# A change to a kernel

A Trainium2 kernel in Tile. Each change is traced through the code before it is run; then its result is given, and at the end why.

## The inputs

From the reference program:

~~~python
D_MODEL = 1024
BATCH = 1
SEQ = 256
DEPTH = 2
GRID_W = 64
CTX_LEN = 256
MIX_WIDTH = D_MODEL
F_WIDTH = D_MODEL // 4
F_GROUPS = 4
F_GROUP_DIM = F_WIDTH // F_GROUPS
ATT_WIDTH = D_MODEL // 2
ATT_HEADS = 4
V_DIM = ATT_WIDTH // ATT_HEADS
QK_DIM = V_DIM // 2
ATT_SCALE = QK_DIM ** -0.5
Q_BLOCK = 128
ROPE_HALF = QK_DIM // 2
ROPE_FREQS = ROPE_HALF // 2
ROPE_BASE = 10000.0
LRU_WIDTH = D_MODEL // 4
LRU_BLOCKS = 4
LRU_BLOCK_DIM = LRU_WIDTH // LRU_BLOCKS
LRU_C = 8.0
CONV_W = 4
CONV_LEFT = (CONV_W - 1) // 2
Q_OFF = F_WIDTH
K_OFF = Q_OFF + ATT_HEADS * 2 * QK_DIM
V_OFF = K_OFF + ATT_HEADS * 2 * QK_DIM
Y_OFF = V_OFF + ATT_WIDTH
R_OFF = Y_OFF + LRU_WIDTH
IN_WIDTH = R_OFF + LRU_WIDTH
N_GROUPS = 4
EXPERTS_PER_GROUP = 8
N_EXPERTS = N_GROUPS * EXPERTS_PER_GROUP
TOP_K = 2
D_EXPERT = D_MODEL // 2
MOE_BLOCK = 256
N_MOD = 6
EPS = 1e-6
kernel_name = 'hybrid_fourier_diffattn_rglru_hmoe_dit'
~~~

The reference program's inputs, by name, type and shape:

~~~text
x: float32 [1, 256, 1024]
c: float32 [1, 1024]
ctx: float32 [1, 256, 1024]
c_ctx: float32 [1024]
w_mod: float32 [2, 1024, 6144]
b_mod: float32 [2, 6144]
norm1_g: float32 [2, 1024]
norm2_g: float32 [2, 1024]
w_in: float32 [2, 1024, 2304]
q_norm_g: float32 [2, 64]
k_norm_g: float32 [2, 64]
lambda_q1: float32 [2, 64]
lambda_k1: float32 [2, 64]
lambda_q2: float32 [2, 64]
lambda_k2: float32 [2, 64]
subln_g: float32 [2, 128]
conv_w: float32 [2, 4, 256]
conv_b: float32 [2, 256]
gate_a_w: float32 [2, 2, 4, 64, 64]
gate_a_b: float32 [2, 2, 256]
gate_x_w: float32 [2, 2, 4, 64, 64]
gate_x_b: float32 [2, 2, 256]
lru_lambda: float32 [2, 2, 256]
w_out: float32 [2, 1024, 1024]
w_group: float32 [2, 1024, 4]
b_group: float32 [2, 4]
w_router: float32 [2, 1024, 32]
b_router: float32 [2, 32]
w1: float32 [2, 32, 1024, 512]
w3: float32 [2, 32, 1024, 512]
w2: float32 [2, 32, 512, 1024]
~~~

## The kernel

This version passes the check below. Parts that the changes do not touch are left out, as marked.

~~~python
import math
from contextlib import ExitStack, nullcontext
import concourse.bass as bass
import concourse.tile as tile
from concourse import mybir
from concourse._compat import with_exitstack
FT = mybir.dt.float32
FR = mybir.dt.float32r
BF = mybir.dt.bfloat16
I32 = mybir.dt.int32
AF = mybir.ActivationFunctionType
OP = mybir.AluOpType
AX = mybir.AxisListType
ET = mybir.EngineType
D = 1024
LAYERS = 2
NE = 32
EPS = 1e-6
CAP = 64
N_S = 18
N_W = 12
IDENT, SELCOL, UTRI, ONES, IOTA, T32, T4, THR, NEGH, ENDA = (
    0, 128, 224, 352, 480, 544, 576, 580, 587, 619)
DFTD, CT, ST, COS, SIN, ENDB = 0, 256, 768, 1280, 1408, 1536
# ... lines 25 to 51 left out
):
    nc = tc.nc
    dbg = dbg or {}
    V, A, G, PE, SP = nc.vector, nc.scalar, nc.gpsimd, nc.tensor, nc.sync
    pp = ctx.enter_context(tc.tile_pool(name="persist", bufs=1))
    sp = ctx.enter_context(tc.tile_pool(name="slots", bufs=N_S))
    wp = ctx.enter_context(tc.tile_pool(name="work", bufs=N_W))
    tp = ctx.enter_context(tc.tile_pool(name="tiny", bufs=1))
    qp = ctx.enter_context(tc.tile_pool(name="psum", bufs=8, space=bass.MemoryType.PSUM))
    dp = ctx.enter_context(tc.tile_pool(name="dram", bufs=1, space=bass.MemoryType.DRAM))
    def S(dt=FT):
        return sp.tile([128, 2048], dt, name="s", tag="s")
    def W(dt=FT):
        return wp.tile([128, 512], dt, name="w", tag="w")
    def PS():
        return qp.tile([128, 512], FT, name="ps", tag="ps")
    def tiny(shape, tag, bufs=2, dt=FT):
        return tp.tile(shape, dt, name=tag, tag=tag, bufs=bufs)
    def f(ap):
        return ap.bitcast(FT)
    def v3(ap, b):
        return ap.rearrange("p (a b) -> p a b", b=b)
    def mm(o, l, r, start, stop):
        PE.matmul(o, l, r, start=start, stop=stop)
    def tap(name, ap):
        if name in dbg:
            G.dma_start(dbg[name], ap)
    xres = pp.tile([128, 4, D], FT, name="xres")
    ca = pp.tile([128, ENDA], FT, name="ca")
    ch = W()[:, 0:128]
    cv = pp.tile([128, CV_END], FT, name="cv")
# ... lines 83 to 89 left out
    def cvs(a, n):
        return cv[:, a:a + n]
    def rpow(o, a, n):
        G.tensor_tensor(out=o, in0=a, in1=negh[:, 0:n], op=OP.pow)
# ... lines 94 to 96 left out
    def issue(n):
        while state["issued"] < min(n, len(stream)):
            key, src, kk = stream[state["issued"]]
            t = S()
            dst = t[:, 0:2048].rearrange("p (k f) -> p k f", k=kk)
            for i, one in enumerate(src if isinstance(src, list) else [src]):
                SP.dma_start(dst[:, i * one.shape[1]:(i + 1) * one.shape[1]], one)
            loaded[key] = t
            state["issued"] += 1
    def take(key):
        while key not in loaded:
            issue(state["issued"] + 1)
        t = loaded.pop(key)
        state["used"] += 1
        return t
    def ahead(n):
        issue(min(state["used"] + n, state["lim"]))
    def kp(ap):
        return ap.rearrange("(k p) f -> p k f", p=128)
    def s_mod(l, n):
        for h in range(2):
            stream.append((("mod", l, n, h), kp(w_mod[l, h * 512:(h + 1) * 512, n * 512:(n + 1) * 512]), 4))
    def s_in(l, a, n, name, hs=(0, 1)):
        if n == 512:
            for h in hs:
                stream.append((("in", l, name, h), kp(w_in[l, h * 512:(h + 1) * 512, a:a + 512]), 4))
        else:
            stream.append((("in", l, name, 0), kp(w_in[l, :, a:a + n]), 8))
    def s_out(l):
        for c in range(2):
            cs = slice(c * 512, (c + 1) * 512)
            stream.append((("out", l, c, 0), [kp(w_out[l, 0:256, cs]), kp(w_out[l, 768:1024, cs])], 4))
            stream.append((("out", l, c, 1), kp(w_out[l, 256:768, cs]), 4))
    def s_exp(l, e):
        for h in range(2):
            stream.append((("w1", l, e, h), kp(w1[l, e, h * 512:(h + 1) * 512, :]), 4))
            stream.append((("w3", l, e, h), kp(w3[l, e, h * 512:(h + 1) * 512, :]), 4))
        for h in range(2):
            stream.append((("w2", l, e, h), kp(w2[l, e, h * 256:(h + 1) * 256, :]), 2))
# ... lines 136 to 165 left out
    bm = pp.tile([128, 512], FT, name="bm")
    A.dma_start(bm, b_rows)
    ps = PS()
    PE.transpose(ps[:, 0:CV_END], ch[0:CV_END, :], ident[0:CV_END, 0:CV_END])
    V.tensor_copy(cv, ps[:, 0:CV_END])
    utri = pp.tile([128, 128], BF, name="utri")
    ones = pp.tile([128, 128], BF, name="ones")
    V.tensor_copy(utri, ca[:, UTRI:UTRI + 128])
    V.tensor_copy(ones, ca[:, ONES:ONES + 128])
    self = pp.tile([128, 3], FR, name="self")
    V.tensor_copy(self[:, 0:2], ca[:, SELCOL:SELCOL + 2])
    V.tensor_copy(self[:, 2:3], ca[:, ONES:ONES + 1])
    cond = pp.tile([128, 8, 32], FT, name="cond")
    V.memset(cond, 0.0)
    A.activation(cond[:, :, 0:2].rearrange("p k c -> p c k"), cvs(CV_C, 16).rearrange("p (c k) -> p c k", c=2), AF.Silu)
    hb = pp.tile([128, 16], FT, name="hb")
    sp4 = pp.tile([128, 8], FT, name="sp4")
    lam = pp.tile([128, 2], FT, name="lam")
    subg = pp.tile([128, 2], FT, name="subg")
    def small_terms():
        V.tensor_scalar(hb, cvs(CV_GA, 16), 0.5, None, op0=OP.mult)
# ... lines 187 to 191 left out
        V.tensor_tensor(out=lb, in0=la, in1=lam8, op=OP.min)
        A.activation(lb, lb, AF.Exp)
        V.tensor_scalar(lc, lb, 2.0, None, op0=OP.add)
# ... lines 195 to 203 left out
        V.tensor_scalar(la, la, 0.0, 4.0, op0=OP.max, op1=OP.mult)
        V.scalar_tensor_tensor(sp4, pol, 8.0, la, op0=OP.mult, op1=OP.add)
# ... lines 206 to 210 left out
        V.reduce_sum(ls, lprv, axis=AX.X)
# ... lines 212 to 219 left out
    ab1 = [pp.tile([128, 2, 8, 2], FT, name=f"ab1_{l}") for l in range(LAYERS)]
    mrow = dp.tile([4, D], FT, name="mrow")
    bc = {}
    def bcast(pb, col, parts):
        for j, e in enumerate(parts):
            mm(pb, self[:, col:col + 1].to_broadcast([128, 128]), e, j == 0, j == 1)
    def mod_chunk(l, n):
        t = [take(("mod", l, n, 0)), take(("mod", l, n, 1))]
        ps = PS()
# ... lines 229 to 252 left out
        def rows():
            e = W(FR), W(FR)
            A.copy(e[0], acc)
            V.tensor_sub(e[1], acc, f(e[0]))
            pb = PS()
            bcast(pb, 2, e)
            V.tensor_add(acc, pb, bm)
            mod_store(l, n, acc)
        return rows
    def mod_store(l, n, t):
        r = l * 8 + n - 4
        A.dma_start(mrow[(n - 4) // 2:(n - 4) // 2 + 1, (n % 2) * 512:(n % 2 + 1) * 512], t[r:r + 1, :])
# ... lines 265 to 293 left out
    def load_n2(l):
        n2[l] = [W(), W()]
        for h in range(2):
            A.dma_start(n2[l][h], norm2_g[l:l + 1, h * 512:(h + 1) * 512].to_broadcast([128, 512]))
    def mod_evac(l, which, h, dst, src):
        if which == 2:
            if l not in n2:
                load_n2(l)
            V.scalar_tensor_tensor(dst, src, 1.0, n2[l][h], op0=OP.add, op1=OP.mult)
        else:
            A.copy(dst, src)
    def mod_reload(l):
        load_n2(l)
        for which in range(4):
            if which % 2 == 0:
                both = S()
            t = both[:, (which % 2) * D:(which % 2 + 1) * D]
            bc[which] = t
            A.dma_start(t, mrow[which:which + 1, :].to_broadcast([128, D]))
            if which == 2:
                for h in range(2):
                    V.scalar_tensor_tensor(t[:, h * 512:(h + 1) * 512], t[:, h * 512:(h + 1) * 512], 1.0, n2[l][h],
                                           op0=OP.add, op1=OP.mult)
    def pairs_of(fl):
        st = []
        def go(i):
            if st:
                st.pop()()
            if i < len(fl):
                st.append((mod_chunk if fl[i][0] else mod_chunk_v)(*fl[i][1:]))
        return go
    def rstd_of(tts, tag):
        ss = tiny([128, 4], tag + "s", 2)
        rs = tiny([128, 4], tag + "r", 2)
        return ss, rs
    def stats(tt, junk, ss, rs):
        A.activation(junk, xres[:, tt], AF.Square, accum_out=ss[:, tt:tt + 1])
        G.tensor_scalar(ss[:, tt:tt + 1], ss[:, tt:tt + 1], 1.0 / D, EPS, op0=OP.mult, op1=OP.add)
        rpow(rs[:, tt:tt + 1], ss[:, tt:tt + 1], 1)
    def norm1(l):
        xn = [S(), S()]
        ss, rs = rstd_of(4, "n1")
        for tt in range(4):
            o = xn[tt // 2][:, (tt % 2) * D:(tt % 2 + 1) * D]
            stats(tt, o, ss, rs)
            V.tensor_scalar(o, xres[:, tt], rs[:, tt:tt + 1], None, op0=OP.mult)
        return xn
    def xpose(xn, d):
        ps = PS()
        for tt in range(4):
            a = (tt % 2) * D + d * 128
            PE.transpose(ps[:, tt * 128:(tt + 1) * 128], xn[tt // 2][:, a:a + 128], ident)
        return ps
    def hmake(l, src, d, hh, hl):
        t = W()
        for c in range(2):
            cs = slice((1 - c) * 256, (2 - c) * 256)
            A.activation(t[:, cs], src[:, cs], AF.Identity, bias=ab1[l][:, 0, d, c:c + 1], scale=ab1[l][:, 1, d, c:c + 1])
        o = slice((d % 4) * 512, (d % 4 + 1) * 512)
        V.tensor_copy(hh[d // 4][:, o], t)
        V.tensor_sub(hl[d // 4][:, o], t, f(hh[d // 4][:, o]))
    def split(src, n=512):
        wh, wl = W(FR), W(FR)
        A.copy(wh[:, 0:n], src)
        G.tensor_sub(wl[:, 0:n], src, f(wh[:, 0:n]))
        return wh, wl
    def win(l, name, n, hh, hl, outs):
        per = 4 if n == 512 else 8
        t, ws = [None], {}
# ... lines 363 to 393 left out
    def mixer(l):
# ... lines 395 to 397 left out
        nt = len(qts)
# ... lines 399 to 449 left out
        def conv(h):
            u = pr[h].rearrange("p (s t) -> p s t", s=2)
            o = xr[:, h * 512:(h + 1) * 512].rearrange("p (s t) -> p s t", s=2)
            cw = CV_CW + 8 * l + h
            V.tensor_scalar(o, u, cvs(cw + 2, 1), cvs(CV_CB + 2 * l + h, 1), op0=OP.mult, op1=OP.add)
            V.scalar_tensor_tensor(o[:, :, 1:], u[:, :, :-1], cvs(cw, 1), o[:, :, 1:], op0=OP.mult, op1=OP.add)
            V.scalar_tensor_tensor(o[:, :, :-1], u[:, :, 1:], cvs(cw + 4, 1), o[:, :, :-1], op0=OP.mult, op1=OP.add)
            V.scalar_tensor_tensor(o[:, :, :-2], u[:, :, 2:], cvs(cw + 6, 1), o[:, :, :-2], op0=OP.mult, op1=OP.add)
        def gelu(h):
            yo = yg[:, h * 512:(h + 1) * 512]
            y2 = W()
            A.activation(y2[:, tok], py[h][:, tok], AF.Square)
            V.tensor_scalar(y2[:, tok], y2[:, tok], 0.044715, 1.0, op0=OP.mult, op1=OP.add)
            V.tensor_mul(y2[:, tok], y2[:, tok], py[h][:, tok])
            A.activation(y2[:, tok], y2[:, tok], AF.Tanh, scale=math.sqrt(2.0 / math.pi))
            V.scalar_tensor_tensor(yo[:, tok], y2[:, tok], 1.0, py[h][:, tok], op0=OP.add, op1=OP.mult)
        def rope_tables(i):
            for j in range(2):
                V.tensor_mul(cg[:, i, j], cb[:, COS + j * 64:COS + (j + 1) * 64], qkg[:, i])
                gsw = qkg[:, i].rearrange("p (h s e) -> p h s e", h=2, s=2)
                sn = cb[:, SIN + j * 64:SIN + (j + 1) * 64].rearrange("p (h s e) -> p h s e", h=2, s=2)
                so = sg[:, i, j].rearrange("p (h s e) -> p h s e", h=2, s=2)
                for s in range(2):
                    V.tensor_mul(so[:, :, s], sn[:, :, s], gsw[:, :, 1 - s])
# ... lines 474 to 498 left out
        def lru_scale(h):
            s1, s2, _ = lru[h]
            A.activation(s2[:, 0:1024], s2[:, 0:1024], AF.Sqrt)
            V.scalar_tensor_tensor(s1[:, 1024:2048], s2[:, 0:1024], 0.5, s1[:, 1024:2048], op0=OP.mult, op1=OP.mult)
# ... lines 503 to 540 left out
        def qk_transpose(i, tt, o):
            pt = PS()
            for h in range(4):
                PE.transpose(pt[:, h * 128:(h + 1) * 128], o[:, h * 128:(h + 1) * 128], ident)
            if i == 1:
                A.copy(v3(kt, 512)[:, :, tt * 128:(tt + 1) * 128], v3(pt, 128))
            else:
                for m in range(2):
                    r = slice(64 * m, 64 * m + 64)
                    (A.copy if m else V.tensor_copy)(v3(qz[m], 512)[r, :, tt * 128:(tt + 1) * 128], v3(pt, 128)[r])
# ... lines 551 to 600 left out
        mixh, mixl = [S(FR), S(FR)], [S(FR), S(FR)]
        zz = S()
        def four_a(tt):
            pz = PS()
            for j in range(2):
                mm(pz[:, j * 256:(j + 1) * 256], uf[j][:, tt * 128:(tt + 1) * 128], cb[:, DFTD:DFTD + 256], True, True)
            A.copy(zz[:, tt * 512:(tt + 1) * 512], pz)
# ... lines 608 to 640 left out
        def att_mix(qt, h, nk, pp_, rr, ir):
            cc = tiny([128, 2], "cc", 4)
            V.reciprocal(cc, rr)
            V.tensor_copy(ir[:, h:h + 1], cc[:, 0:1])
            V.scalar_tensor_tensor(cc[:, 1:2], cc[:, 1:2], lam[:, l:l + 1], rr[:, 0:1], op0=OP.mult, op1=OP.mult)
            V.scalar_tensor_tensor(pp_[0][:, 0:nk], pp_[1][:, 0:nk], cc[:, 1:2], pp_[0][:, 0:nk], op0=OP.mult, op1=OP.add)
        def att_t(nk, pp_):
            pt = PS()
            for t in range(nk // 128):
                PE.transpose(pt[:, t * 128:(t + 1) * 128], pp_[0][:, t * 128:(t + 1) * 128], ident)
            A.copy(pp_[1][:, 0:nk], pt[:, 0:nk])
        def att_av(h, nk, pp_, po):
            n = nk // 128
            for t in range(n):
                mm(po[:, h * 128:(h + 1) * 128], pp_[1][:, t * 128:(t + 1) * 128],
                   vt[:, t * 512 + h * 128:t * 512 + (h + 1) * 128], t == 0, t == n - 1)
        def att_norm(po, ir):
            sq = W()
            A.activation(sq, po, AF.Square)
            ss = tiny([128, 4], "as", 2)
            V.reduce_sum(ss, v3(sq, 128), axis=AX.X)
            G.tensor_tensor(out=ss, in0=ss, in1=ir, op=OP.mult)
            G.tensor_tensor(out=ss, in0=ss, in1=ir, op=OP.mult)
            G.tensor_scalar(ss, ss, 1.0 / 128, EPS, op0=OP.mult, op1=OP.add)
            fs = tiny([128, 4], "af", 2)
            rpow(fs, ss, 4)
            G.tensor_tensor(out=fs, in0=fs, in1=ir, op=OP.mult)
            V.tensor_tensor(out=v3(sq, 128), in0=v3(po, 128), in1=fs[:, :, None].to_broadcast([128, 4, 128]), op=OP.mult)
            return sq
        def att_out(qt, sq):
            pt = PS()
            for h in range(4):
                PE.transpose(pt[:, h * 128:(h + 1) * 128], sq[:, h * 128:(h + 1) * 128], ident)
            t = W()
            A.activation(t, pt, AF.Identity, scale=subg[:, l:l + 1])
            tap(f"att{l}{qt}", t)
            oh = v3(mixh[0], 512)[:, :, qt * 128:(qt + 1) * 128]
            ol = v3(mixl[0], 512)[:, :, qt * 128:(qt + 1) * 128]
            V.tensor_copy(oh, v3(t, 128))
            G.tensor_sub(ol, v3(t, 128), f(oh))
        fill = []
        for h in range(2):
            fill += [lambda h=h, d=d: lru_gates(h, d) for d in range(2)]
            fill += [lambda h=h: lru_scale(h), lambda h=h: lru_scan(h)]
        fill = [lambda tt=tt: four_a(tt) for tt in qts] + [lambda j=j: four_b(j) for j in range(2)] + fill
        mods = []
        if l == 0:
            gm = pairs_of(plan["att"])
            mods = [lambda i=i: (gm(i), ahead(LOOK_MIX)) for i in range(len(plan["att"]) + 1)]
        seq = [(qt, h) for qt in qts for h in range(4)]
        po, ir, pend, outs = {}, {}, None, None
        ns = len(seq) + 2
        nf, nm = len(fill), len(mods)
        for i in range(ns):
            if i < len(seq):
                qt, h = seq[i]
                if h == 0:
                    po[qt] = PS()
                    ir[qt] = tiny([128, 4], "ir", 3)
                nk, pp_, rr = att_scores(qt, h)
            if pend is not None:
                att_t(*pend[2:4])
            if i < len(seq):
                att_mix(qt, h, nk, pp_, rr, ir[qt])
            if outs is not None:
                att_out(*outs)
                outs = None
            while nf - len(fill) < (i + 1) * nf / ns and fill:
                fill.pop(0)()
            while nm - len(mods) < (i + 1) * nm / ns and mods:
                mods.pop(0)()
            if pend is not None:
                q_, h_ = pend[0:2]
                att_av(h_, *pend[2:4], po[q_])
                if h_ == 3:
                    outs = (q_, att_norm(po[q_], ir[q_]))
            pend = (qt, h, nk, pp_) if i < len(seq) else None
        if l:
            mod_reload(l)
        return mixh, mixl
    def proj_prep(l, mixh, mixl):
        tts = (2, 3) if l == LAYERS - 1 else (0, 1, 2, 3)
        nt = len(tts)
        r = {"tts": tts, "nt": nt}
        wg = W()
        G.memset(wg[:, 288:352], 0.0)
        A.dma_start(wg[:, 0:288].rearrange("p (k f) -> p k f", f=36), kp(w_gr[l]))
        bg = tiny([128, 36], "bg", 1)
        A.dma_start(bg, b_gr[l:l + 1].to_broadcast([128, 36]))
        raw = [[take(("out", l, c, b)) for b in range(2)] for c in range(2)]
        s1h, s1l = [S(FR), S(FR)], [S(FR), S(FR)]
        ss = tiny([128, 4, 2], "n2s", 2)
        rs = tiny([128, 4], "n2r", 2)
        def square(i, c):
            j = W()
            A.activation(j, xres[:, tts[i], c * 512:(c + 1) * 512], AF.Square, accum_out=ss[:, i, c:c + 1])
        def gsl(i, c):
            a = (D if tts[i] < 2 else 0) + c * 512
            return slice(a, a + 512)
        def prods(p, i, kk, wh, wl):
            a = slice(kk % 4 * 512 + tts[i] * 128, kk % 4 * 512 + (tts[i] + 1) * 128)
            b = 1 - kk // 4
            mm(p, mixh[b][:, a], wh, kk == 0, False)
            mm(p, mixl[b][:, a], wh, False, False)
            mm(p, mixh[b][:, a], wl, False, kk == 7)
        def src(c, kk):
            return raw[c][kk // 4][:, kk % 4 * 512:(kk % 4 + 1) * 512]
        ws = {}
        pw = [PS() for _ in range(nt)]
        for kk in range(8):
            for j in range(kk, min(kk + 3, 8)):
                if j not in ws:
                    ws[j] = split(src(0, j))
            o = slice(kk % 4 * 512, (kk % 4 + 1) * 512)
            A.copy(s1h[kk // 4][:, o], src(1, kk))
            V.tensor_sub(s1l[kk // 4][:, o], src(1, kk), f(s1h[kk // 4][:, o]))
            wh, wl = ws.pop(kk)
            for i in range(nt):
                prods(pw[i], i, kk, wh, wl)
        for i, tt in enumerate(tts):
            t_ = W()
            V.tensor_tensor(out=t_, in0=pw[i], in1=bc[0][:, gsl(i, 0)], op=OP.mult)
            G.tensor_add(xres[:, tt, 0:512], xres[:, tt, 0:512], t_)
            square(i, 0)
        hh = [S(FR) for _ in range(nt // 2)]
        hl = [S(FR) for _ in range(nt // 2)]
        buf = S()
        pl = PS()
        def stage_a(i, p):
            x = xres[:, tts[i], 512:1024]
            t_ = W()
            V.tensor_tensor(out=t_, in0=p, in1=bc[0][:, gsl(i, 1)], op=OP.mult)
            V.tensor_add(x, x, t_)
            square(i, 1)
        def stage_b(i):
            t = buf[:, i % 2 * D:(i % 2 + 1) * D]
            for c in range(2):
                V.tensor_mul(t[:, c * 512:(c + 1) * 512], xres[:, tts[i], c * 512:(c + 1) * 512], bc[2][:, gsl(i, c)])
            V.tensor_add(rs[:, i:i + 1], ss[:, i, 0:1], ss[:, i, 1:2])
            V.tensor_scalar(rs[:, i:i + 1], rs[:, i:i + 1], 1.0 / D, EPS, op0=OP.mult, op1=OP.add)
            rpow(rs[:, i:i + 1], rs[:, i:i + 1], 1)
            for c in range(2):
                tc_ = t[:, c * 512:(c + 1) * 512]
                V.scalar_tensor_tensor(tc_, tc_, rs[:, i:i + 1], bc[1][:, gsl(i, c)], op0=OP.mult, op1=OP.add)
        def stage_c(i):
            t = buf[:, i % 2 * D:(i % 2 + 1) * D]
            o = slice(i % 2 * D, (i % 2 + 1) * D)
            tT = [W(), W()]
            for b in range(2):
                pt = PS()
                for k in range(4):
                    a = (b * 4 + k) * 128
                    PE.transpose(pt[:, k * 128:(k + 1) * 128], t[:, a:a + 128], ident)
                A.copy(tT[b], pt)
            A.copy(hh[i // 2][:, o], t)
            G.tensor_sub(hl[i // 2][:, o], t, f(hh[i // 2][:, o]))
            for k in range(8):
                mm(pl[:, i * 96:(i + 1) * 96], tT[k // 4][:, k % 4 * 128:(k % 4 + 1) * 128], wg[:, k * 36:k * 36 + 96],
                   k == 0, k == 7)
            tap(f"h2_{l}{tts[i]}", t)
        for i in range(nt):
            p = PS()
            for kk in range(8):
                o = slice(kk % 4 * 512, (kk % 4 + 1) * 512)
                prods(p, i, kk, s1h[kk // 4][:, o], s1l[kk // 4][:, o])
            if i:
                stage_c(i - 1)
            stage_a(i, p)
            stage_b(i)
        stage_c(nt - 1)
        tap(f"xmid{l}", xres)
        r["hh"], r["hl"] = hh, hl
        scr, sat = [W()], [0]
        def scratch(*shape):
            n = math.prod(shape)
            if sat[0] + n > 512:
                scr.append(W())
                sat[0] = 0
            v = scr[-1][:, sat[0]:sat[0] + n]
            sat[0] += n
            if len(shape) == 3:
                return v.rearrange("p (a b c) -> p a b c", a=shape[0], b=shape[1])
            return v.rearrange("p (a b) -> p a b", a=shape[0]) if len(shape) == 2 else v
        lg = scratch(nt, 36)
        V.tensor_tensor(out=lg, in0=pl[:, 0:nt * 96].rearrange("p (t f) -> p t f", f=96)[:, :, 0:36],
                        in1=bg[:, None, :].to_broadcast([128, nt, 36]), op=OP.add)
        gl = lg[:, :, 0:4]
        c1 = [scratch(nt) for i in range(8)]
        def b3(a, n):
            return a[:, :, None].to_broadcast([128, nt, n])
        t4 = ca[:, T4:T4 + 4][:, None, :].to_broadcast([128, nt, 4])
        t32 = ca[:, T32:T32 + 32][:, None, :].to_broadcast([128, nt, 32])
        g4 = scratch(nt, 4)
        g5 = scratch(nt, 4)
        V.reduce_max(c1[0], gl, axis=AX.X)
        V.tensor_tensor(out=g4, in0=gl, in1=b3(c1[0], 4), op=OP.subtract)
        A.activation(g5, g4, AF.Exp)
        V.reduce_sum(c1[1], g5, axis=AX.X)
        V.reciprocal(c1[1], c1[1])
        V.tensor_tensor(out=g4, in0=gl, in1=b3(c1[0], 4), op=OP.is_equal)
        V.tensor_tensor(out=g4, in0=g4, in1=t4, op=OP.mult)
        V.reduce_max(c1[0], g4, axis=AX.X)
        V.tensor_tensor(out=g4, in0=g4, in1=b3(c1[0], 4), op=OP.is_equal)
        V.tensor_scalar(g4, g4, 1e30, -1e30, op0=OP.mult, op1=OP.add)
        em = scratch(nt, 32)
        V.tensor_copy(em, lg[:, :, 4:36])
        emv = em.rearrange("p t (g e) -> p (t g) e", g=4)
        V.tensor_tensor(out=emv, in0=emv, in1=g4.rearrange("p t g -> p (t g)")[:, :, None].to_broadcast([128, nt * 4, 8]), op=OP.add)
        oh = [scratch(nt, 32) for i in range(2)]
        for i in range(2):
            m = c1[2 + i]
            V.reduce_max(m, em, axis=AX.X)
            V.tensor_tensor(out=oh[i], in0=em, in1=b3(m, 32), op=OP.is_equal)
            V.tensor_tensor(out=oh[i], in0=oh[i], in1=t32, op=OP.mult)
            V.reduce_max(c1[4], oh[i], axis=AX.X)
            V.tensor_tensor(out=oh[i], in0=oh[i], in1=b3(c1[4], 32), op=OP.is_equal)
            if i == 0:
                V.scalar_tensor_tensor(em, oh[0], -2e30, em, op0=OP.mult, op1=OP.add)
        V.tensor_sub(c1[3], c1[3], c1[2])
        A.activation(c1[5], c1[3], AF.Exp)
        V.tensor_scalar(c1[6], c1[5], 1.0, None, op0=OP.add)
        V.reciprocal(c1[6], c1[6])
        V.tensor_mul(c1[6], c1[6], c1[1])
        V.tensor_mul(c1[7], c1[6], c1[5])
        mk = scratch(nt, 32)
        mb = tiny([128, nt, 32], "mb", 1, BF)
        V.tensor_add(mk, oh[0], oh[1])
        V.tensor_copy(mb, mk)
        wt = tiny([128, nt, 32], "wt", 1)
        V.tensor_tensor(out=wt, in0=oh[0], in1=b3(c1[6], 32), op=OP.mult)
        V.tensor_tensor(out=em, in0=oh[1], in1=b3(c1[7], 32), op=OP.mult)
        V.tensor_add(wt, wt, em)
        wb = tiny([128, nt, 32, 3], "wb", 1, BF)
        V.tensor_copy(em, wt)
        for i in range(3):
            V.tensor_copy(wb[:, :, :, i], em)
            if i < 2:
                V.tensor_tensor(out=em, in0=em, in1=wb[:, :, :, i], op=OP.subtract)
        pr = PS()
        for i in range(nt):
            for j in range(i + 1):
                mm(pr[:, i * 32:(i + 1) * 32], utri if j == i else ones, mb[:, j, :], j == 0, j == i)
        pc = PS()
        for j in range(nt):
            mm(pc[:, 0:32], ones, mb[:, j, :], j == 0, j == nt - 1)
        rm = tiny([128, nt, 32], "rm", 1)
        V.scalar_tensor_tensor(rm.rearrange("p t e -> p (t e)"), pr[:, 0:nt * 32], 1.0, mk.rearrange("p t e -> p (t e)"),
                               op0=OP.add, op1=OP.mult)
        V.tensor_scalar(rm, rm, -1.0, None, op0=OP.add)
        rm3 = tiny([128, nt, 16, 3], "rm3", 1)
        rv = rm.rearrange("p t (a b) -> p t a b", b=2)
        V.tensor_copy(rm3[:, :, :, 0:2], rv)
        V.tensor_copy(rm3[:, :, :, 2], rv[:, :, :, 0])
        cnt = scratch(32)[0:1]
        V.tensor_copy(cnt, pc[0:1, 0:32])
        nb = scratch(32, 7)[0:1]
        V.tensor_tensor(out=nb, in0=cnt[:, :, None].to_broadcast([1, 32, 7]),
                        in1=ca[0:1, THR:THR + 7][:, None, :].to_broadcast([1, 32, 7]), op=OP.is_gt)
        nbs = scratch(32)[0:1]
        V.reduce_sum(nbs, nb, axis=AX.X)
        nbi = tiny([1, 32], "nbi", 1, I32)
        V.tensor_copy(nbi, nbs)
        tap(f"rm{l}", rm)
        tap(f"wt{l}", wt)
        r.update(rm=rm, rm3=rm3, wt=wt, wb=wb, nbi=nbi)
        return r
    def moe(l, r, n_exp=NE):
        tts, nt, hh, hl = r["tts"], r["nt"], r["hh"], r["hl"]
        g2 = bc[3]
        iota = ca[:, IOTA:IOTA + 64]
        def hsl(t, i, d):
            return t[i // 2][:, (i % 2) * D + d * 128:(i % 2) * D + (d + 1) * 128]
        ohs, xts, wss, ots = {}, {}, {}, {}
        def onehot(g):
            o = tp.tile([128, 4, 2, 3, 64], FR, name="oh", tag="oh", bufs=1)
            for i in range(nt):
                V.tensor_tensor(
                    out=o[:, i].rearrange("p a b s -> p (a b) s"),
                    in0=iota[:, None, :].to_broadcast([128, 6, 64]),
                    in1=r["rm3"][:, i, 2 * g:2 * g + 2, :].rearrange("p a b -> p (a b)")[:, :, None].to_broadcast([128, 6, 64]),
                    op=OP.is_equal)
            ohs[g] = o
        def gather(g):
            o = ohs[g]
            ob = tp.tile([128, 4, 256], BF, name="ob", tag="ob", bufs=1)
            for i in range(nt):
                A.copy(ob[:, i].rearrange("p (a s) -> p a s", a=2), f(o[:, i, :, 0:2].rearrange("p a b s -> p a (b s)")))
            pw = PS()
            for pr in range(2):
                e = 4 * g + 2 * pr
                for i in range(nt):
                    mm(pw[:, pr * 8:pr * 8 + 6], ob[:, i, pr * 128:(pr + 1) * 128],
                       r["wb"][:, i, e:e + 2, :].rearrange("p a b -> p (a b)"), i == 0, i == nt - 1)
            ws = tiny([128, 2], "ws", 2)
            for q in range(2):
                rr = slice(64 * q, 64 * q + 64)
                V.reduce_sum(ws[rr, :], pw[rr, 0:16].rearrange("p (a b) -> p a b", b=8)[:, :, 3 * q:3 * q + 3], axis=AX.X)
            wss[g] = ws
            xt = S()
            for dd in range(4):
                ps = PS()
                for j in range(2):
                    d = 2 * dd + j
                    n = 0
                    for i in range(nt):
                        for t in (hh, hl):
                            mm(ps[:, j * 256:(j + 1) * 256], hsl(t, i, d), o[:, i, :, 0:2].rearrange("p a b s -> p a (b s)"),
                               n == 0, n == 2 * nt - 1)
                            n += 1
                (V.tensor_copy if dd % 2 else A.copy)(xt[:, dd * 512:(dd + 1) * 512], ps)
            xts[g] = xt
        def onehot_t(p):
            o = ohs[p // 2]
            res = []
            for q in range(2):
                pt = PS()
                for i in range(nt):
                    src = o[:, i, p % 2].rearrange("p b s -> p (b s)")[:, 64 * q:64 * q + 128]
                    PE.transpose(pt[:, i * 128:(i + 1) * 128], f(src), ident)
                t = W(FR)
                (V.tensor_copy if q else A.copy)(t[:, 0:nt * 128], pt[:, 0:nt * 128])
                res.append(t)
            ots[p] = res
        def up(e, xcol, wa, wb_, ps):
            a = 64 * (e % 2)
            for k in range(8):
                s = slice((k % 4) * 512, (k % 4 + 1) * 512)
                mm(ps[a:a + 64, :], xcol(k), wa[k // 4][:, s], k == 0, k == 7)
                mm(ps[64 - a:128 - a, :], xcol(k), wb_[k // 4][:, s], k == 0, k == 7)
            return ps
        def act(e, ps, ws, sh):
            a = 64 * (e % 2)
            A.activation(sh[a:a + 64, :], ps[a:a + 64, :], AF.Silu)
            V.scalar_tensor_tensor(sh[a:a + 64, :], sh[a:a + 64, :], ws, ps[64 - a:128 - a, :], op0=OP.mult, op1=OP.mult)
        def hid_t(e, sh, pt):
            a = 64 * (e % 2)
            for k in range(4):
                PE.transpose(pt[:, k * 64:(k + 1) * 64], sh[a:a + 64, k * 128:(k + 1) * 128], ident[a:a + 64, a:a + 64])
            ht = tiny([128, 256], "ht", 2)
            A.copy(ht, pt[:, 0:256])
            return ht
        def down(ht, wd, o0, o1):
            for k in range(4):
                for h, o in enumerate((o0, o1)):
                    s = (k % 2) * 1024 + h * 512
                    mm(o, ht[:, k * 64:(k + 1) * 64], wd[k // 2][:, s:s + 512], k == 0, k == 3)
        def parts(ps):
            yh, yl = W(FR), W(FR)
            A.copy(yh, ps)
            V.tensor_sub(yl, ps, f(yh))
            return yh, yl
        def add(tt, h, ps, t=None):
            c = slice(h * 512, (h + 1) * 512)
            gg = (D if tt < 2 else 0) + h * 512
            t = W() if t is None else t
            V.tensor_tensor(out=t, in0=ps, in1=g2[:, gg:gg + 512], op=OP.mult)
            G.tensor_add(xres[:, tt, c], xres[:, tt, c], t)
        def combine(ot, ys):
            for h in range(2):
                for i, tt in enumerate(tts):
                    ps = PS()
                    for j, y in enumerate(ys[h]):
                        mm(ps, ot[h][:, i * 128:(i + 1) * 128], y, j == 0, j == 1)
                    add(tt, h, ps)
        def overflow(e, wa, wb_, wd):
            v = nc.values_load(r["nbi"][0:1, e:e + 1], min_val=0, max_val=nt * 128 // CAP - 1)
            with tc.If(v > 0):
                rc = tiny([128, 4], "rc", 1)
                V.tensor_copy(rc[:, 0:nt], r["rm"][:, :, e])
                with tc.For_i(0, v, 1):
                    o, ot, y0, y1 = [W(FR) for _ in range(4)]
                    s0, s1 = W(), W()
                    pa, pb = PS(), PS()
                    V.tensor_scalar(rc[:, 0:nt], rc[:, 0:nt], -float(CAP), None, op0=OP.add)
                    for i in range(nt):
                        V.tensor_tensor(out=o[:, i * 128:(i + 1) * 128].rearrange("p (b s) -> p b s", b=2),
                                        in0=iota[:, None, :].to_broadcast([128, 2, 64]),
                                        in1=rc[:, i:i + 1][:, :, None].to_broadcast([128, 2, 64]), op=OP.is_equal)
                    for h, p in enumerate((pa, pb)):
                        n = 0
                        for i in range(nt):
# ... lines 1022 to 1040 left out
                    for h, (p, y) in enumerate(((pa, y0), (pb, y1))):
                        for k in range(4):
                            c = (k % 2) * 1024 + h * 512
                            mm(p, s1[:, k * 128:(k + 1) * 128], wd[k // 2][:, c:c + 512], k == 0, k == 3)
                        A.copy(y, p)
                        V.tensor_sub(y[64:128, :], p[64:128, :], f(y[64:128, :]))
                    for h, y in enumerate((y0, y1)):
                        for i, tt in enumerate(tts):
                            p, t = (pa, pb)[i % 2], (s0, s1)[i % 2]
                            mm(p, ot[:, i * 128:(i + 1) * 128], y, True, True)
                            c = slice(h * 512, (h + 1) * 512)
                            gg = (D if tt < 2 else 0) + h * 512
                            V.scalar_tensor_tensor(t, p, r["wt"][:, i, e:e + 1], g2[:, gg:gg + 512], op0=OP.mult, op1=OP.mult)
                            (V if i == 2 else G).tensor_add(xres[:, tt, c], xres[:, tt, c], t)
        onehot(0)
        gather(0)
        onehot_t(0)
        prev = None
        for p in range(n_exp // 2):
            px, py = None, None
            sh = tiny([128, 512], "sh", 1)
            for q in range(2):
# ... lines 1063 to 1065 left out
                for key in ("w1", "w3", "w1", "w3", "w2", "w2"):
                    h = len(wt_.get(key, []))
                    wt_.setdefault(key, []).append(take((key, l, e, h)))
                xt = xts[g]
# ... lines 1070 to 1090 left out
    LOOK, LOOK_MIX = 11, 5
    state["lim"] = first_1 + 5
    for l in range(LAYERS):
        mix = mixer(l)
        with tc.manual_schedule():
# ... lines 1096 to 1099 left out
            moe(l, r, n_exp)
        tap(f"x{l}", xres)
        state["lim"] = 1 << 30
    SP.dma_start(out.rearrange("(t p) d -> p t d", p=128), xres[:, 2:4])
def constants(np):
    a = np.zeros((128, ENDA), np.float32)
    i = np.arange(128)
    a[:, IDENT:IDENT + 128] = np.eye(128)
    a[i % 32 == 0, SELCOL] = 1
    a[i % 32 == 1, SELCOL + 1] = 1
    a[:, UTRI:UTRI + 128] = i[:, None] < i[None]
    a[:, ONES:ONES + 128] = 1
    a[:, IOTA:IOTA + 64] = np.arange(64)
    a[:, T32:T32 + 32] = 32 - np.arange(32)
    a[:, T4:T4 + 4] = 4 - np.arange(4)
    a[:, THR:THR + 7] = 64 * np.arange(1, 8)
    a[:, NEGH:NEGH + 32] = -0.5
    b = np.zeros((128, ENDB), np.float32)
    j = np.arange(64)
    ang = 2 * np.pi * ((j[:, None] * j[None]) % 64) / 64
    for g in range(2):
        s = slice(g * 64, g * 64 + 64)
        b[s, DFTD + g * 64:DFTD + g * 64 + 64] = np.cos(ang)
        b[s, DFTD + 128 + g * 64:DFTD + 128 + g * 64 + 64] = np.sin(ang)
# ... lines 1124 to 1138 left out
_OUTS = [((256, 1024), "float32")]
# ... lines 1140 to 1142 left out
    ca, cb = constants(np)
# ... lines 1144 to 1164 left out
def kernel(**inputs):
# ... lines 1166 to 1170 left out
    for name, a in arrays_of(inputs).items():
        a = np.ascontiguousarray(a)
        arrays[f"in_{name}"] = a
        args.append(nc.dram_tensor(f"in_{name}", a.shape, mybir.dt.from_np(a.dtype), kind="ExternalInput").ap())
    for i, (shape, dtype) in enumerate(_OUTS):
        args.append(nc.dram_tensor(f"out_{i}", shape, mybir.dt.from_np(np.dtype(dtype)), kind="ExternalOutput").ap())
# ... lines 1177 to 1181 left out
~~~

## The check

Each version is built for the chip and then run in the instruction-level simulator with its race detector on. The run must end, and the outputs must be finite and agree with the reference within bounds. A version can fail by a data race, a semaphore race, a deadlock, NaN or inf, wrong values, a read of memory that it has not written, or a refusal by the build. The simulator fills memory that was never written with NaN and refuses most reads of bytes that still belong to an earlier tile. Tile gives a tile its slot at its first write; tiles of one tag take their slots in the order in which the code first writes them, while other ready work may be reordered; a deadlock over slots is found when the kernel is built.

## Change 1, to the kernel above

~~~diff
--- before.py
+++ after.py
@@ -689,7 +689,7 @@
             mods = [lambda i=i: (gm(i), ahead(LOOK_MIX)) for i in range(len(plan["att"]) + 1)]
         seq = [(qt, h) for qt in qts for h in range(4)]
         po, ir, pend, outs = {}, {}, None, None
-        ns = len(seq) + 2
+        ns = len(seq) + 1
         nf, nm = len(fill), len(mods)
         for i in range(ns):
             if i < len(seq):
@@ -705,6 +705,11 @@
             if outs is not None:
                 att_out(*outs)
                 outs = None
+            if i == ns - 2:
+                if l:
+                    mod_reload(l)
+                raw = [[take(("out", l, c, b)) for b in range(2)] for c in range(2)]
+                pre = [split(raw[0][0][:, k * 512:(k + 1) * 512]) for k in range(2)]
             while nf - len(fill) < (i + 1) * nf / ns and fill:
                 fill.pop(0)()
             while nm - len(mods) < (i + 1) * nm / ns and mods:
@@ -715,10 +720,8 @@
                 if h_ == 3:
                     outs = (q_, att_norm(po[q_], ir[q_]))
             pend = (qt, h, nk, pp_) if i < len(seq) else None
-        if l:
-            mod_reload(l)
-        return mixh, mixl
-    def proj_prep(l, mixh, mixl):
+        return mixh, mixl, raw, pre, lambda: att_out(*outs)
+    def proj_prep(l, mixh, mixl, raw, pre, last_out):
         tts = (2, 3) if l == LAYERS - 1 else (0, 1, 2, 3)
         nt = len(tts)
         r = {"tts": tts, "nt": nt}
@@ -727,7 +730,6 @@
         A.dma_start(wg[:, 0:288].rearrange("p (k f) -> p k f", f=36), kp(w_gr[l]))
         bg = tiny([128, 36], "bg", 1)
         A.dma_start(bg, b_gr[l:l + 1].to_broadcast([128, 36]))
-        raw = [[take(("out", l, c, b)) for b in range(2)] for c in range(2)]
         s1h, s1l = [S(FR), S(FR)], [S(FR), S(FR)]
         ss = tiny([128, 4, 2], "n2s", 2)
         rs = tiny([128, 4], "n2r", 2)
@@ -745,16 +747,18 @@
             mm(p, mixh[b][:, a], wl, False, kk == 7)
         def src(c, kk):
             return raw[c][kk // 4][:, kk % 4 * 512:(kk % 4 + 1) * 512]
-        ws = {}
+        ws = dict(enumerate(pre))
         pw = [PS() for _ in range(nt)]
         for kk in range(8):
-            for j in range(kk, min(kk + 3, 8)):
-                if j not in ws:
+            if kk == 1:
+                last_out()
+            for j in range(2, min(kk + 3, 8)):
+                if j >= kk and j not in ws:
                     ws[j] = split(src(0, j))
             o = slice(kk % 4 * 512, (kk % 4 + 1) * 512)
             A.copy(s1h[kk // 4][:, o], src(1, kk))
             V.tensor_sub(s1l[kk // 4][:, o], src(1, kk), f(s1h[kk // 4][:, o]))
-            wh, wl = ws.pop(kk)
+            wh, wl = ws[kk]
             for i in range(nt):
                 prods(pw[i], i, kk, wh, wl)
         for i, tt in enumerate(tts):
@@ -767,15 +771,18 @@
         buf = S()
         pl = PS()
         def stage_a(i, p):
+            premul(i, 0)
             x = xres[:, tts[i], 512:1024]
             t_ = W()
             V.tensor_tensor(out=t_, in0=p, in1=bc[0][:, gsl(i, 1)], op=OP.mult)
             V.tensor_add(x, x, t_)
             square(i, 1)
+        def premul(i, c):
+            t = buf[:, i % 2 * D + c * 512:i % 2 * D + (c + 1) * 512]
+            V.tensor_mul(t, xres[:, tts[i], c * 512:(c + 1) * 512], bc[2][:, gsl(i, c)])
         def stage_b(i):
             t = buf[:, i % 2 * D:(i % 2 + 1) * D]
-            for c in range(2):
-                V.tensor_mul(t[:, c * 512:(c + 1) * 512], xres[:, tts[i], c * 512:(c + 1) * 512], bc[2][:, gsl(i, c)])
+            premul(i, 1)
             V.tensor_add(rs[:, i:i + 1], ss[:, i, 0:1], ss[:, i, 1:2])
             V.tensor_scalar(rs[:, i:i + 1], rs[:, i:i + 1], 1.0 / D, EPS, op0=OP.mult, op1=OP.add)
             rpow(rs[:, i:i + 1], rs[:, i:i + 1], 1)
@@ -793,21 +800,26 @@
                     PE.transpose(pt[:, k * 128:(k + 1) * 128], t[:, a:a + 128], ident)
                 A.copy(tT[b], pt)
             A.copy(hh[i // 2][:, o], t)
-            G.tensor_sub(hl[i // 2][:, o], t, f(hh[i // 2][:, o]))
             for k in range(8):
                 mm(pl[:, i * 96:(i + 1) * 96], tT[k // 4][:, k % 4 * 128:(k % 4 + 1) * 128], wg[:, k * 36:k * 36 + 96],
                    k == 0, k == 7)
             tap(f"h2_{l}{tts[i]}", t)
+        def low(i):
+            o = slice(i % 2 * D, (i % 2 + 1) * D)
+            G.tensor_sub(hl[i // 2][:, o], buf[:, o], f(hh[i // 2][:, o]))
         for i in range(nt):
             p = PS()
             for kk in range(8):
+                if i and kk == 6:
+                    stage_c(i - 1)
                 o = slice(kk % 4 * 512, (kk % 4 + 1) * 512)
                 prods(p, i, kk, s1h[kk // 4][:, o], s1l[kk // 4][:, o])
-            if i:
-                stage_c(i - 1)
             stage_a(i, p)
             stage_b(i)
+            if i:
+                low(i - 1)
         stage_c(nt - 1)
+        low(nt - 1)
         tap(f"xmid{l}", xres)
         r["hh"], r["hl"] = hh, hl
         scr, sat = [W()], [0]
@@ -833,19 +845,14 @@
         g4 = scratch(nt, 4)
         g5 = scratch(nt, 4)
         V.reduce_max(c1[0], gl, axis=AX.X)
-        V.tensor_tensor(out=g4, in0=gl, in1=b3(c1[0], 4), op=OP.subtract)
-        A.activation(g5, g4, AF.Exp)
-        V.reduce_sum(c1[1], g5, axis=AX.X)
-        V.reciprocal(c1[1], c1[1])
         V.tensor_tensor(out=g4, in0=gl, in1=b3(c1[0], 4), op=OP.is_equal)
         V.tensor_tensor(out=g4, in0=g4, in1=t4, op=OP.mult)
-        V.reduce_max(c1[0], g4, axis=AX.X)
-        V.tensor_tensor(out=g4, in0=g4, in1=b3(c1[0], 4), op=OP.is_equal)
+        V.reduce_max(c1[1], g4, axis=AX.X)
+        V.tensor_tensor(out=g4, in0=g4, in1=b3(c1[1], 4), op=OP.is_equal)
         V.tensor_scalar(g4, g4, 1e30, -1e30, op0=OP.mult, op1=OP.add)
         em = scratch(nt, 32)
-        V.tensor_copy(em, lg[:, :, 4:36])
-        emv = em.rearrange("p t (g e) -> p (t g) e", g=4)
-        V.tensor_tensor(out=emv, in0=emv, in1=g4.rearrange("p t g -> p (t g)")[:, :, None].to_broadcast([128, nt * 4, 8]), op=OP.add)
+        V.tensor_tensor(out=em.rearrange("p t (g e) -> p t g e", g=4), in0=lg[:, :, 4:36].rearrange("p t (g e) -> p t g e", g=4),
+                        in1=g4[:, :, :, None].to_broadcast([128, nt, 4, 8]), op=OP.add)
         oh = [scratch(nt, 32) for i in range(2)]
         for i in range(2):
             m = c1[2 + i]
@@ -856,26 +863,8 @@
             V.tensor_tensor(out=oh[i], in0=oh[i], in1=b3(c1[4], 32), op=OP.is_equal)
             if i == 0:
                 V.scalar_tensor_tensor(em, oh[0], -2e30, em, op0=OP.mult, op1=OP.add)
-        V.tensor_sub(c1[3], c1[3], c1[2])
-        A.activation(c1[5], c1[3], AF.Exp)
-        V.tensor_scalar(c1[6], c1[5], 1.0, None, op0=OP.add)
-        V.reciprocal(c1[6], c1[6])
-        V.tensor_mul(c1[6], c1[6], c1[1])
-        V.tensor_mul(c1[7], c1[6], c1[5])
-        mk = scratch(nt, 32)
         mb = tiny([128, nt, 32], "mb", 1, BF)
-        V.tensor_add(mk, oh[0], oh[1])
-        V.tensor_copy(mb, mk)
-        wt = tiny([128, nt, 32], "wt", 1)
-        V.tensor_tensor(out=wt, in0=oh[0], in1=b3(c1[6], 32), op=OP.mult)
-        V.tensor_tensor(out=em, in0=oh[1], in1=b3(c1[7], 32), op=OP.mult)
-        V.tensor_add(wt, wt, em)
-        wb = tiny([128, nt, 32, 3], "wb", 1, BF)
-        V.tensor_copy(em, wt)
-        for i in range(3):
-            V.tensor_copy(wb[:, :, :, i], em)
-            if i < 2:
-                V.tensor_tensor(out=em, in0=em, in1=wb[:, :, :, i], op=OP.subtract)
+        V.tensor_add(mb, oh[0], oh[1])
         pr = PS()
         for i in range(nt):
             for j in range(i + 1):
@@ -883,26 +872,43 @@
         pc = PS()
         for j in range(nt):
             mm(pc[:, 0:32], ones, mb[:, j, :], j == 0, j == nt - 1)
-        rm = tiny([128, nt, 32], "rm", 1)
-        V.scalar_tensor_tensor(rm.rearrange("p t e -> p (t e)"), pr[:, 0:nt * 32], 1.0, mk.rearrange("p t e -> p (t e)"),
-                               op0=OP.add, op1=OP.mult)
-        V.tensor_scalar(rm, rm, -1.0, None, op0=OP.add)
         rm3 = tiny([128, nt, 16, 3], "rm3", 1)
-        rv = rm.rearrange("p t (a b) -> p t a b", b=2)
-        V.tensor_copy(rm3[:, :, :, 0:2], rv)
-        V.tensor_copy(rm3[:, :, :, 2], rv[:, :, :, 0])
-        cnt = scratch(32)[0:1]
-        V.tensor_copy(cnt, pc[0:1, 0:32])
-        nb = scratch(32, 7)[0:1]
-        V.tensor_tensor(out=nb, in0=cnt[:, :, None].to_broadcast([1, 32, 7]),
-                        in1=ca[0:1, THR:THR + 7][:, None, :].to_broadcast([1, 32, 7]), op=OP.is_gt)
-        nbs = scratch(32)[0:1]
-        V.reduce_sum(nbs, nb, axis=AX.X)
+        prv = pr[:, 0:nt * 32].rearrange("p (t a b) -> p t a b", t=nt, b=2)
+        mbv = mb.rearrange("p t (a b) -> p t a b", b=2)
+        V.scalar_tensor_tensor(rm3[:, :, :, 0:2], prv, 1.0, mbv, op0=OP.add, op1=OP.mult)
+        V.scalar_tensor_tensor(rm3[:, :, :, 2], prv[:, :, :, 0], 1.0, mbv[:, :, :, 0], op0=OP.add, op1=OP.mult)
+        wt = tiny([128, nt, 32], "wt", 1)
+        wb = tiny([128, nt, 32, 3], "wb", 1, BF)
         nbi = tiny([1, 32], "nbi", 1, I32)
-        V.tensor_copy(nbi, nbs)
-        tap(f"rm{l}", rm)
-        tap(f"wt{l}", wt)
-        r.update(rm=rm, rm3=rm3, wt=wt, wb=wb, nbi=nbi)
+        def late():
+            V.tensor_tensor(out=g4, in0=gl, in1=b3(c1[0], 4), op=OP.subtract)
+            A.activation(g5, g4, AF.Exp)
+            V.tensor_sub(c1[3], c1[3], c1[2])
+            A.activation(c1[5], c1[3], AF.Exp)
+            cnt = scratch(32)[0:1]
+            V.tensor_copy(cnt, pc[0:1, 0:32])
+            nb = scratch(32, 7)[0:1]
+            V.tensor_tensor(out=nb, in0=cnt[:, :, None].to_broadcast([1, 32, 7]),
+                            in1=ca[0:1, THR:THR + 7][:, None, :].to_broadcast([1, 32, 7]), op=OP.is_gt)
+            nbs = scratch(32)[0:1]
+            V.reduce_sum(nbs, nb, axis=AX.X)
+            V.tensor_copy(nbi, nbs)
+            V.reduce_sum(c1[1], g5, axis=AX.X)
+            V.reciprocal(c1[1], c1[1])
+            V.tensor_scalar(c1[6], c1[5], 1.0, None, op0=OP.add)
+            V.reciprocal(c1[6], c1[6])
+            V.tensor_mul(c1[6], c1[6], c1[1])
+            V.tensor_mul(c1[7], c1[6], c1[5])
+            V.tensor_tensor(out=wt, in0=oh[0], in1=b3(c1[6], 32), op=OP.mult)
+            V.tensor_tensor(out=em, in0=oh[1], in1=b3(c1[7], 32), op=OP.mult)
+            V.tensor_add(wt, wt, em)
+            V.tensor_copy(em, wt)
+            for i in range(3):
+                V.tensor_copy(wb[:, :, :, i], em)
+                if i < 2:
+                    V.tensor_tensor(out=em, in0=em, in1=wb[:, :, :, i], op=OP.subtract)
+            tap(f"wt{l}", wt)
+        r.update(rm3=rm3, wt=wt, wb=wb, nbi=nbi, late=late)
         return r
     def moe(l, r, n_exp=NE):
         tts, nt, hh, hl = r["tts"], r["nt"], r["hh"], r["hl"]
@@ -922,6 +928,22 @@
             ohs[g] = o
         def gather(g):
             o = ohs[g]
+            xt = S()
+            for dd in range(4):
+                ps = PS()
+                for j in range(2):
+                    d = 2 * dd + j
+                    n = 0
+                    for i in range(nt):
+                        for t in (hh, hl):
+                            mm(ps[:, j * 256:(j + 1) * 256], hsl(t, i, d), o[:, i, :, 0:2].rearrange("p a b s -> p a (b s)"),
+                               n == 0, n == 2 * nt - 1)
+                            n += 1
+                (V.tensor_copy if dd % 2 else A.copy)(xt[:, dd * 512:(dd + 1) * 512], ps)
+            xts[g] = xt
+            slot_weights(g)
+        def slot_weights(g):
+            o = ohs[g]
             ob = tp.tile([128, 4, 256], BF, name="ob", tag="ob", bufs=1)
             for i in range(nt):
                 A.copy(ob[:, i].rearrange("p (a s) -> p a s", a=2), f(o[:, i, :, 0:2].rearrange("p a b s -> p a (b s)")))
@@ -936,19 +958,6 @@
                 rr = slice(64 * q, 64 * q + 64)
                 V.reduce_sum(ws[rr, :], pw[rr, 0:16].rearrange("p (a b) -> p a b", b=8)[:, :, 3 * q:3 * q + 3], axis=AX.X)
             wss[g] = ws
-            xt = S()
-            for dd in range(4):
-                ps = PS()
-                for j in range(2):
-                    d = 2 * dd + j
-                    n = 0
-                    for i in range(nt):
-                        for t in (hh, hl):
-                            mm(ps[:, j * 256:(j + 1) * 256], hsl(t, i, d), o[:, i, :, 0:2].rearrange("p a b s -> p a (b s)"),
-                               n == 0, n == 2 * nt - 1)
-                            n += 1
-                (V.tensor_copy if dd % 2 else A.copy)(xt[:, dd * 512:(dd + 1) * 512], ps)
-            xts[g] = xt
         def onehot_t(p):
             o = ohs[p // 2]
             res = []
@@ -1006,7 +1015,7 @@
             v = nc.values_load(r["nbi"][0:1, e:e + 1], min_val=0, max_val=nt * 128 // CAP - 1)
             with tc.If(v > 0):
                 rc = tiny([128, 4], "rc", 1)
-                V.tensor_copy(rc[:, 0:nt], r["rm"][:, :, e])
+                V.tensor_copy(rc[:, 0:nt], r["rm3"][:, :, e // 2, e % 2])
                 with tc.For_i(0, v, 1):
                     o, ot, y0, y1 = [W(FR) for _ in range(4)]
                     s0, s1 = W(), W()
@@ -1053,6 +1062,7 @@
                             V.scalar_tensor_tensor(t, p, r["wt"][:, i, e:e + 1], g2[:, gg:gg + 512], op0=OP.mult, op1=OP.mult)
                             (V if i == 2 else G).tensor_add(xres[:, tt, c], xres[:, tt, c], t)
         onehot(0)
+        r["late"]()
         gather(0)
         onehot_t(0)
         prev = None
@@ -1109,7 +1119,7 @@
     a[i % 32 == 1, SELCOL + 1] = 1
     a[:, UTRI:UTRI + 128] = i[:, None] < i[None]
     a[:, ONES:ONES + 128] = 1
-    a[:, IOTA:IOTA + 64] = np.arange(64)
+    a[:, IOTA:IOTA + 64] = np.arange(1, 65)
     a[:, T32:T32 + 32] = 32 - np.arange(32)
     a[:, T4:T4 + 4] = 4 - np.arange(4)
     a[:, THR:THR + 7] = 64 * np.arange(1, 8)
~~~

### Trace

1. Hunks in order.
 - `ns` falls by one: loop trips, fill and mods pacing.
 - A block at `i == ns - 2`: `mod_reload` (2 S, 2 W), four `take`s of "out" (S), two `split`s (4 W).
 - `mixer` returns `raw, pre` and a deferred `att_out`; `proj_prep` takes them and drops its own takes.
 - `ws` starts from `pre`; `last_out()` runs at `kk == 1`.
 - `premul` writes half of a block's part of `buf` early; `stage_c` moves inside the matmul chain; `low` writes `hl`.
 - Router: `em` is formed in one add, `mk` and `rm` vanish, `rm3` comes from PSUM, weights and counts move to `late`.
 - `gather` is split into the token gather and `slot_weights`; overflow reads `rm3`; `late` is called after `onehot(0)`; IOTA becomes 1..64.

2. Loop end. Layer 0 has 16 entries in `seq`, so ns=17. At i=15 head 3 of the last block is scored. At i=16 `pend` holds that head: `att_t`, `att_av`, then `outs = (q_, att_norm(...))`. The old i=17 did only `att_out`. The lambda reads `outs` after the loop, so it sees that tuple. At i=ns-1 the bounds `(i + 1) * nf / ns` and its mods twin equal nf and nm, so both lists empty. No work is lost.

3. Fill order at the new block. Layer 0: nf = 4+2+8 = 14; after i=14 the bound is 12.35, so 13 are done and one `lru_scan` remains. Layer 1, if `qts` has two blocks: ns=9, nf=12; after i=6 the bound 9.33 leaves `lru_scale(1)` and `lru_scan(1)`. The fills feeding `mixh[1]` are therefore all issued before `proj_prep` reads it.

4. Could the early S tiles deadlock on 18 slots? At the block, `zz` has had its last reader in `four_b` if that is its consumer, and the first `lru` set has passed its scan. The remaining printed work (`att_t`, `att_av`, `lru_scale`) introduces no S tile; `lru_scan` is left out, as are most S lifetimes. The four out tiles were already needed next in the stream, and `take` issues whatever precedes them in stream order. Not closable in full; the printed lines show no cycle.

5. W slots, 12. `pre` holds 4. Around it are the `pp_` tiles of two heads (the allocation in `att_scores` is left out), `sq`, and in layer 1 the two `n2` tiles, which are released after the `which == 2` multiply. In `proj_prep`: `sq` 1, `pre` 4, `wg` 1, `ws[2]` 2, `t` of `att_out` 1, `ws[3]` 2 gives 11. `ws[4]` at kk=2 needs the slots of `ws[0]`, whose last readers are the kk=0 matmuls, issued before the transposes of `last_out`. Keeping dictionary entries without `pop` adds no device reader. The count fits.

6. `last_out` against readers. `prods` uses `b = 1 - kk // 4`, so kk 0..3 read `mixh[1]` and kk 4..7 read `mixh[0]`. `att_out` writes `mixh[0]`/`mixl[0]` at kk=1, before kk=4. On TensorE its transposes wait only for `sq`, made by earlier VectorE work that needs no later matmul. Banks: nt `pw` plus `pt`, at most 5, with `po` freed by `att_norm`. No circular wait.

7. Split range: kk=0 gives j in 2..2, kk=1 makes 3, kk=5 makes 7, kk=7 makes none. Indices 0 and 1 come from `raw[0][0]` columns k*512, the same bytes as `src(0, 0)` and `src(0, 1)`. Every `ws[kk]` exists.

8. `buf`. For i=2, `premul(2, 0)` overwrites half 0. Its old readers are `stage_c(0)`, issued in trip 1, and `low(0)`, issued after `stage_b(1)`; both precede trip 2, and Tile orders the overwrite. For the last trip, `low(nt-1)` follows `stage_c(nt-1)`, which writes the `hh` it subtracts. `premul(i, 0)` reads `xres[..., 0:512]`, finished by the earlier `G.tensor_add`; columns 512.. are multiplied only in `stage_b`, after `stage_a` added to them.

9. Does `stage_c(i-1)` inside the open chain of `p` destroy sums? The Trainium skill's PSUM page says a first matmul clears written bits of its own bank and quadrants. `p`, `pt` and `pl` are separate one-bank tiles, so `p` keeps its bits. Inside `pl` groups open one after another on disjoint 96-column ranges, each complete before the next start. Data of finished groups survives the clear.

10. Router. `c1[0]` now keeps the group maximum, with the tie value in `c1[1]`; `late` forms `gl - c1[0]` first and overwrites `c1[1]` by the sum afterwards. `c1[2]`, `c1[3]` and `oh` remain live with no intervening overwrite. The new `em` add writes all nt*32 values. Its operands have three free dims; the Trainium skill's vector-operands page gives tensor_tensor three 3-D patterns, and its SBUF page carries partitions separately through dim 0. Legal. `mb` gets 0/1 sums, exact in bf16.

11. `rm3`: `(pr + 1) * mb` is rank+1 for chosen tokens and 0 otherwise. The old code subtracted 1 and compared with 0..63; now IOTA is 1..64, so rank 0 matches the first slot and 0 matches none. Column 2 repeats b=0. One PSUM input and one SBUF input is legal on VectorE. Overflow copies `rm3[:, :, e // 2, e % 2]`, the entry for e, to `rc` and subtracts 64 per trip from `rc`; zeros go negative. THR counts are unaffected. Another hidden use of `rm` or `iota` in the left-out lines cannot be ruled out.

12. `late`. Scratch for nt=4: 144+32+16+16+128+128=464, then the second `oh` opens a second W at 128; cnt 32, nb 224 and nbs 32 reach 416. No third tile. `pc` stays in its bank until `cnt`. `nbi`, `wt` and `wb` are written before `gather(0)` calls `slot_weights(0)` and before any overflow load, since `late` is issued first. `hl` is complete by then, so the gather reads no unwritten bytes.

13. `mod_reload(1)` earlier: `mrow` is written by `mod_store`, and the att mods run in layer 0 only; Tile tracks that tile. Layer 0's `g2` was bound before `bc` is replaced. The caller of `proj_prep` is left out; `mix = mixer(l)` fits unpacking the longer tuple.

14. Weighing: no certain fault remains. The riskiest access is the early S and W allocation in the attention tail, whose exact occupancy rests on left-out lines; the order in `prods` and the release of `ws[0]` at kk=0 close the printed part. A pass is forecast, with a slot deadlock as the main alternative.

Verdict before the run: it passes the check (chance of passing: 77 in 100).

### Result

The version deadlocked.

~~~text
DeadlockException: Deadlock detected!
Tile s_2296 (needed by I-2309, InstTensorTensor from kernel.py::760) is waiting for a slot of tag 's' (without tag= or offset=, a tile's tag is its name) of pool 'slots' (bufs=18); all of that tag's slots are held by s_1281, s_1282, s_1283, s_1284, s_1767, s_1903, s_2030, s_2056, s_2141, s_2143, s_2179, s_2199, s_2201, s_2254, s_2256, s_2258, s_2260, s_2294.
If the tiles on a line above must be live at the same time, raise bufs= for their tag or give some of them another tag.
  line 1187, in kernel: with tile.TileContext(nc) as tc:
~~~

## Trying a fix

The message says `s_2296`, needed by `InstTensorTensor` at kernel.py:760, finds all 18 slots held. Counting the hunk, 760 is `V.tensor_sub(s1l[kk // 4][:, o], ...)`; `s_2294` is likely `s1h[0]`. `s_1281` to `s_1284` are likely `mixh` and `mixl`; nine later ones likely the four `bc`, the four out tiles and one expert tile. The last four, `s_2254` to `s_2260`, are likely expert tiles, as single-DMA tiles are two numbers apart. The four early `take`s at `i == ns - 2` raise `state["used"]` before a remaining mod calls `ahead(LOOK_MIX)`, so it issues four more tiles: 4+4+4+5+1 = 18. Experts cannot run before `s1l` exists. The lookahead must not count out tiles still held; correcting it there keeps the early splits.

~~~diff
--- before.py
+++ after.py
@@ -687,7 +687,8 @@
         if l == 0:
             gm = pairs_of(plan["att"])
-            mods = [lambda i=i: (gm(i), ahead(LOOK_MIX)) for i in range(len(plan["att"]) + 1)]
+            mods = [lambda i=i: (gm(i), ahead(LOOK_MIX - sum(map(len, raw)))) for i in range(len(plan["att"]) + 1)]
         seq = [(qt, h) for qt in qts for h in range(4)]
         po, ir, pend, outs = {}, {}, None, None
+        raw = []
         ns = len(seq) + 1
         nf, nm = len(fill), len(mods)
~~~

After the takes `raw` holds four tiles, so the remaining mods look one stream entry past them, as in the passing kernel. That leaves 13 held slots and room for all four `s1h` and `s1l` tiles. Later, once `raw` is released, 4 mix, 4 `bc`, 1 expert, 4 split, 4 `hh`/`hl` and `buf` make at most 18, as before the change. Risks are a hidden fault in W slots, or layer 1's earlier `mod_reload`, whose surroundings are partly left out. Chance of passing: 77 in 100.

The patched version passed the check.

The run confirms that with the smaller look-ahead the build orders every slot and the outputs agree; the patched version was not run on a chip. The patch cures the fault for the check: the late prefetch goes back to its earlier depth, giving up four early tiles, while the early `take` and `split` calls stay. Moving those calls behind the loop would be another place to mend. Which tile each holder was remains likely, since `plan` is left out.

## Why change 1 failed

The rule that decides the case comes from the message: one tag has 18 slots. An expert tile is read only in `moe`, so a prefetch made in the mixer holds its slot through `proj_prep`, and four more leave no room for `s1l[0]`.

Before the change the out tiles were taken in `proj_prep`, after the last `ahead` of the mixer. The look-ahead of 5 then included those four tiles, so the stream held five slots there instead of nine.

On a chip. The build stops while the instructions are being ordered, so no program exists and nothing reaches a chip.

The trace in hindsight. Step 4 went wrong. It says "The four out tiles were already needed next in the stream" and ends "the printed lines show no cycle". It counted the tiles taken but not what taking them does to `state["used"]`, and so assumed the prefetch depth unchanged. It also listed the remaining printed work without the layer-0 `mods`, whose `ahead` reaches `S()` through `issue`.

The printed `take`, `ahead` and `mods` lambda show the risk, provided a `mods` entry is left after trip 14, which takes nine or more entries; `plan` is left out, but the four late holders fit that, and the patch changes the program only if such an entry is left. `gsl` for `bc[0]` to `bc[2]`, and `gg` in `add` for `bc[3]`, reach column 2D in layer 0, which shows that each `bc` entry there fills a whole tile, so the `bc` tiles could be counted too.

Step 14 kept a slot deadlock as the alternative, but without this mechanism. It said that the order in `prods` and the release of `ws[0]` "close the printed part"; those concern order and W slots, not S slots. The counts in steps 3, 5 and 12 hold.

To carry over. When a `take` that advances a used counter moves ahead of prefetch calls computed from that counter, recount the slots as tiles still held plus the full look-ahead, up to the next tiles of the same tag.
